# A change to a kernel

A Trainium2 kernel in raw Bass. Each change is traced through the code before it is run; then its result is given, and at the end why.

## The inputs

From the reference program:

~~~python
D_MODEL = 1024
BATCH = 1
SEQ = 256
DEPTH = 2
DEC_BATCH = 8
DEC_SEQ = 16
PAST_LEN = 512
CHUNK = 64
QBLK = 128
N_MIXERS = 2
N_MLA = (DEPTH + 1) // 2
N_RET = DEPTH // 2
MLA_HEADS = D_MODEL // 128
QK_NOPE = 128
QK_ROPE = 64
V_HEAD = 128
Q_LORA = 3 * D_MODEL // 8
KV_LORA = D_MODEL // 4
MLA_SCALE = (QK_NOPE + QK_ROPE) ** -0.5
RET_HEADS = 4
RET_DK = D_MODEL // RET_HEADS
RET_DV = 2 * D_MODEL // RET_HEADS
FFN_DIM = 256 * ((8 * D_MODEL // 3 + 255) // 256)
EPS = 1e-6
ROPE_THETA = 10000.0
kernel_name = 'mla_retention_macaron_stream_step'
_drawn_inputs = setup_inputs
def setup_inputs(seed: int = 0) -> dict:
    key = jax.random.key(seed)
    ks = iter(jax.random.split(key, 40))
    D, F = D_MODEL, FFN_DIM
    def nrm(shape, scale=1.0):
        return jax.random.normal(next(ks), shape, jnp.float32) * scale
    def gain(shape):
        return 1.0 + 0.01 * jax.random.normal(next(ks), shape, jnp.float32)
    return {
        'x_prompt': nrm((BATCH, SEQ, D)),
        'x_sample': nrm((DEC_BATCH, DEC_SEQ, D)),
        'cache_ckv': nrm((N_MLA, DEC_BATCH, PAST_LEN, KV_LORA)),
        'cache_kpe': nrm((N_MLA, DEC_BATCH, PAST_LEN, QK_ROPE)),
        'state_ret': nrm((N_RET, DEC_BATCH, RET_HEADS, RET_DK, RET_DV)),
        'norm_ffn1': gain((DEPTH, D)),
        'w_ffn1_gate': nrm((DEPTH, D, F), D ** -0.5),
        'w_ffn1_up': nrm((DEPTH, D, F), D ** -0.5),
        'w_ffn1_down': nrm((DEPTH, F, D), F ** -0.5),
        'norm_mix': gain((DEPTH, D)),
        'w_dq': nrm((N_MLA, D, Q_LORA), D ** -0.5),
        'q_norm': gain((N_MLA, Q_LORA)),
        'w_uq': nrm((N_MLA, Q_LORA, MLA_HEADS * (QK_NOPE + QK_ROPE)), Q_LORA ** -0.5),
        'w_dkv': nrm((N_MLA, D, KV_LORA + QK_ROPE), D ** -0.5),
        'kv_norm': gain((N_MLA, KV_LORA)),
        'w_uk': nrm((N_MLA, KV_LORA, MLA_HEADS, QK_NOPE), KV_LORA ** -0.5),
        'w_uv': nrm((N_MLA, KV_LORA, MLA_HEADS, V_HEAD), KV_LORA ** -0.5),
        'w_o_mla': nrm((N_MLA, MLA_HEADS * V_HEAD, D), (MLA_HEADS * V_HEAD) ** -0.5),
        'w_ret_in': nrm((N_RET, D, 2 * RET_HEADS * RET_DK + 2 * RET_HEADS * RET_DV), D ** -0.5),
        'ret_gn': gain((N_RET, RET_HEADS * RET_DV)),
        'w_ret_out': nrm((N_RET, RET_HEADS * RET_DV, D), (RET_HEADS * RET_DV) ** -0.5),
        'norm_ffn2': gain((DEPTH, D)),
        'w_ffn2_gate': nrm((DEPTH, D, F), D ** -0.5),
        'w_ffn2_up': nrm((DEPTH, D, F), D ** -0.5),
        'w_ffn2_down': nrm((DEPTH, F, D), F ** -0.5),
        'norm_final': gain((D,)),
    }
def setup_inputs(seed=0):
    import zlib
    import numpy as np
    out = dict(_drawn_inputs(seed))
    spreads = {}
    factors = {'norm_ffn1': 6.905,
     'norm_mix': 3.635,
     'q_norm': 8.0,
     'kv_norm': 5.83,
     'ret_gn': 64.0,
     'norm_ffn2': 21.911,
     'norm_final': 31.365}
    for name, (base, spread) in spreads.items():
        noise = np.random.default_rng([zlib.crc32(name.encode()), seed]).standard_normal(out[name].shape)
        drawn = base * np.exp(spread * noise) if base else spread * noise
        out[name] = jnp.asarray(drawn.astype(out[name].dtype))
    for name, factor in factors.items():
        out[name] = (out[name] * factor).astype(out[name].dtype)
    return out
~~~

## The kernel

This version passes the check below. Parts that the changes do not touch are left out, as marked.

~~~python
import math
from contextlib import ExitStack
import concourse.bass as bass
import numpy as np
from concourse import mybir
from concourse.alu_op_type import AluOpType as ALU
F32 = mybir.dt.float32
F32R = mybir.dt.float32r
ACT = mybir.ActivationFunctionType
AX = mybir.AxisListType
P = 128
D_MODEL, SEQ, DEPTH, DEC_BATCH, DEC_SEQ, PAST_LEN = 1024, 256, 2, 8, 16, 512
CHUNK, QBLK = 64, 128
MLA_HEADS, NOPE, ROPE, Q_LORA, KV_LORA = D_MODEL // 128, 128, 64, 3 * D_MODEL // 8, D_MODEL // 4
MLA_SCALE = (NOPE + ROPE) ** -0.5
# ... lines 16 to 20 left out
T = SEQ + DEC_BATCH * DEC_SEQ
TT = T // P
KD = D_MODEL // P
KF = FFN_DIM // P
KQ = Q_LORA // P
KV = KV_LORA // P
SLOT = 2 * KD * P
UQ = 2 * (NOPE + ROPE)
# ... lines 29 to 38 left out
def stream_kernel(nc, a, out):
    ctx = ExitStack()
    with ctx:
# ... lines 42 to 49 left out
        def sem(name):
            if name not in sems:
                sems[name] = ctx.enter_context(nc.semaphore(name))
            return sems[name]
# ... lines 54 to 56 left out
        RAW = sb("RAW", [P, 2, SLOT])
        WH = sb("WH", [P, 2, SLOT], F32R)
        WL = sb("WL", [P, 2, SLOT], F32R)
# ... lines 60 to 63 left out
        var = sb("var", [P, T + TT])
# ... lines 65 to 81 left out
        def load(sp, c, s, pieces):
            if not (isinstance(c, int) and c < 2):
                sp.wait_ge(lo_done, c - 1)
            for (lo, hi), src in pieces:
                dst = RAW[:, s, lo:hi].rearrange("p (k n) -> p k n", n=src.shape[2])
                sp.dma_start(dst, src).then_inc(raw_in[s], 16)
        def cuts(s, width):
            if width != KQ * UQ:
                return [(lambda W: W[:, s, 0:width], RAW[:, s, 0:width])]
            raw = RAW[:, s, 0:width].rearrange("p (c n) -> p c n", n=NOPE + ROPE)
            n = 2 * KQ * NOPE
            return [(lambda W: W[:, s, 0:n].rearrange("p (c n) -> p c n", n=NOPE), raw[:, :, 0:NOPE]),
                    (lambda W: W[:, s, n:width].rearrange("p (c n) -> p c n", n=ROPE), raw[:, :, NOPE:])]
        def split_hi(act, c, s, turn, width):
# ... lines 96 to 98 left out
            for dst, src in cuts(s, width):
                ins = act.activation(dst(WH), src, ACT.Copy)
            ins.then_inc(hi_done, 1)
        def split_lo(dve, c, s, width):
            dve.wait_ge(hi_done, c + 1)
            for dst, src in cuts(s, width):
                ins = dve.tensor_tensor(dst(WL), src, dst(WH).bitcast(F32), ALU.subtract)
            ins.then_inc(lo_done, 1)
# ... lines 107 to 114 left out
        def norm_tile_dve(dve, s, m, g):
            dve.wait_ge(sem("xh"), m + (KD * s + 1))
            dve.scalar_tensor_tensor(tile(XL, m), tile(X, m), g, tile(XH, m).bitcast(F32),
                                     ALU.mult, ALU.subtract).then_inc(sem("xl"), 1)
        def norm_sums_pool(pool, s, base=0):
            pool.wait_ge(sem(f"x_ready{s}"), base + 1)
            pool.tensor_tensor(acc[:, :], X[:, 0, :], X[:, 0, :], ALU.mult).then_inc(sem("acc"), 1)
            with pool.Fori(1, KD) as m:
                pool.wait_ge(sem(f"x_ready{s}"), m + (base + 1))
                pool.wait_ge(sem("acc"), m + KD * s)
                pool.tensor_tensor(sq[:, 0, :], tile(X, m), tile(X, m), ALU.mult).then_inc(sem("sq"), 1)
                pool.wait_ge(sem("sq"), m + (KD - 1) * s)
                pool.tensor_tensor(acc[:, :], acc[:, :], sq[:, 0, :], ALU.add).then_inc(sem("acc"), 1)
# ... lines 128 to 134 left out
        def norm_root_dve(dve, s, columns=slice(0, T + TT)):
            dve.wait_ge(sem("sum_done"), s + 1)
            dve.tensor_scalar(var[:, columns], norm_ps[:, columns], 1.0 / D_MODEL, EPS, ALU.mult, ALU.add)\
               .then_inc(sem("var_done"), 1)
            dve.wait_ge(sem("var_done"), 2 * s + 1)
            dve.reciprocal(var[:, columns], var[:, columns]).then_inc(sem("var_done"), 1)
        def norm_root_act(act, s, columns=slice(0, T + TT)):
            act.wait_ge(sem("var_done"), 2 * s + 2)
            act.activation(rsb[:, columns], var[:, columns], ACT.Sqrt).then_inc(sem("rs"), 1)
# ... lines 144 to 183 left out
        def start_pool(pool):
            pool.memset(ones[:, :], 1.0).then_inc(sem("ones_set"), 1)
            for k in range(1, KD):
                pool.wait_ge(sem("sq"), k)
                pool.wait_ge(sem("acc"), k)
                pool.tensor_tensor(acc[:, :], acc[:, :], (sq[:, 0, :], upd[:, :])[k % 2], ALU.add).then_inc(sem("acc"), 1)
# ... lines 190 to 201 left out
        class Ffn:
# ... lines 203 to 309 left out
            def dve(self, dve):
                def gate_pair(i, widths):
                    for j in (0, 1):
# ... lines 313 to 316 left out
                        dve.tensor_tensor(gs[:, j, :], gate_ps[j][:, 0:T], rsb[:, 0:T], ALU.mult).then_inc(self.scaled, 1)
                        dve.wait_ge(self.silu_done, n + (self.n0 + 1))
                        dve.wait_ge(multiplied, c + 1)
                        dve.tensor_tensor(au[:, j, :], up_ps[j][:, 0:T], si[:, j, :], ALU.mult).then_inc(self.act_done, 1)
# ... lines 321 to 333 left out
                def down_pair(i, widths):
                    for q in (0, 1):
                        m = 2 * i + q
                        c = down(m, widths[q])
                        dve.scalar_tensor_tensor(upd[:, :], down_ps[q][:, 0:T], 0.5, rsb[:, 0:T], ALU.mult, ALU.mult)\
                           .then_inc(self.upd_done, 1)
                        dve.wait_ge(self.upd_done, m + (self.m0 + 1))
                        dve.tensor_tensor(tile(X, m), tile(X, m), upd[:, :], ALU.add).then_inc(self.x_ready, 1)
# ... lines 342 to 379 left out
        def end_dve(dve):
# ... lines 381 to 383 left out
            for t in (0, 2):
                dve.tensor_scalar(ytok[:, t, :], ytok[:, t, :], rsb[:, T + t:T + t + 1], None, ALU.mult).then_inc(sem("y_done0"), 1)
        def end_sp(sp):
            for t in range(TT):
                sp.wait_ge(sem(f"y_done{t % 2}"), t // 2 + 1)
                dst = out["y_prompt"][0, t * P:(t + 1) * P, :] if t < SEQ // P else \
                    out["y_sample"].rearrange("b s d -> (b s) d")
                sp.dma_start(dst, ytok[:, t, :]).then_inc(sem("stored"), 16)
# ... lines 392 to 396 left out
        LR = KV_LORA + ROPE
        with ExitStack() as r:
            mtab = sb("mtab", [P, P + 2 * T], F32, r)
            rot, mcos, msin = mtab[:, 0:P], mtab[:, P:P + T], mtab[:, P + T:P + 2 * T]
# ... lines 401 to 403 left out
            qp = sb("qp", [ROPE, MLA_HEADS, T], F32, r)
            ckvT = sb("ckvT", [P, KV, T], F32, r)
            kpT = sb("kpT", [ROPE, T], F32, r)
# ... lines 407 to 409 left out
            wukT = sb("wukT", [P, MLA_HEADS, KV_LORA], F32, r)
            qps = sb("qps", [ROPE, DEC_BATCH, MLA_HEADS, DEC_SEQ], F32, r)
            lat = sb("lat", [P, KV, DEC_BATCH, MLA_HEADS, DEC_SEQ], F32, r)
            with ExitStack() as r1:
# ... lines 414 to 417 left out
                pe_raw = sb("pe_raw", [P, T], F32, r1)
                pe_cos = sb("pe_cos", [P, T], F32, r1)
                pe_sin = sb("pe_sin", [P, T], F32, r1)
                rq = sb("rq", [P, T], F32, r1)
                rkv = sb("rkv", [P, T], F32, r1)
                acc_q = sb("acc_q", [P, T], F32, r1)
                acc_kv = sb("acc_kv", [P, T], F32, r1)
            with ExitStack() as r2:
                NCB = 4
                cc = sb("cc", [P, NCB, NC, KV_LORA], F32, r2)
                cp = sb("cp", [P, NCB, NC, ROPE], F32, r2)
                stat = sb("stat", [P, 2, 8], F32, r2)
                with ExitStack() as r3:
                    val = sb("val", [P, NP, D_MODEL], F32, r3)
# ... lines 432 to 438 left out
        class Mla:
# ... lines 440 to 450 left out
            def sp(self, sp):
# ... lines 452 to 460 left out
                sp.dma_start(mtab[:, :], a["c_mla"]).then_inc(sem("mtab_in"), 16)
# ... lines 462 to 471 left out
            def sp_attention(self, sp):
                sp.wait_ge(multiplied, self.c0 + 7)
                sp.wait_ge(sem("m_rope"), 3 + 3 * 4)
                for b in range(DEC_BATCH):
                    if b == NCB:
                        for t in range(TT):
                            sp.wait_ge(sem("m_tok"), t + 1)
                            for o, n, lo, hi in (("ckv", KV_LORA, 0, KV_LORA), ("kpe", ROPE, KV_LORA, LR)):
                                if t < SEQ // P:
                                    dst = out[f"new_{o}_prompt"][0, 0, t * P:(t + 1) * P, :]
                                else:
                                    dst = out[f"new_{o}_sample"][0].rearrange("b s d -> (b s) d")
                                sp.dma_start(dst, tok[:, t, lo:hi]).then_inc(sem("stored"), 16)
# ... lines 485 to 490 left out
            def pe(self, pe):
# ... lines 492 to 513 left out
                pe.wait_ge(sem("m_proj"), 2)
                projection(2, KD, XH, XL, two, False, q_sum)
                def rotate(n):
                    pe.wait_ge(sem("m_proj"), 6 + 3 * n)
                    if n == 0:
                        pe.wait_ge(sem("mtab_in"), 16)
                    if n >= 1:
                        pe.wait_ge(sem("m_turn_read"), n)
                    pe.matmul(misc_ps[:, 0:T], rot, pe_raw[:, :], start=True, stop=True).then_inc(sem("m_turned"), 1)
                for g in range(4):
                    q, s = 3 + g, (c0 + 3 + g) % 2
                    pe.wait_ge(lo_done, c0 + q + 1)
                    for part in range(3):
                        ps = (gate_ps, up_ps, down_ps)[part][q % 2]
                        def w(Wt, k):
                            lo = (2 * k + part if part < 2 else 2 * KQ + k) * P
                            return Wt[:, s, lo:lo + P]
                        pe.wait_ge(sem("m_proj"), self.proj_before(g, part))
                        if part == 1:
                            rotate(g)
                        if part == 1 and g == 0:
                            pe.wait_ge(sem("m_acc_kv"), KV)
                            pe.wait_ge(sem("m_var_q"), 1)
                            pe.matmul(norm_ps[:, 0:T], ones[:, :], acc_kv[:, :], start=True, stop=True).then_inc(sem("m_sskv"), 1)
                        for k in range(KQ):
                            if g == 0 and part == 0:
                                pe.wait_ge(sem("m_cql"), k + 1)
                            mm = product(pe, ps[:, 0:T], w, k, cqh[:, k, :], cql[:, k, :], k == 0, k == KQ - 1)
                        mm.then_inc(multiplied if part == 2 else sem("m_part0"), 1)
                rotate(4)
                self.pe_prompt(pe)
                self.pe_sample(pe)
                for g in range(KD // 2):
                    q = 7 + g
                    pe.wait_ge(lo_done, c0 + q + 1)
                    s = (c0 + q) % 2
                    if g >= 2:
                        pe.wait_ge(sem(f"x_ready{self.s + 1}"), 2 * g - 2)
                    for part, ps in enumerate((gate_ps[g % 2], up_ps[g % 2])):
                        def w(W, k):
                            return two(W[:, s, :], part, k)
                        for k in range(KD):
                            if g == 0 and part == 0:
                                pe.wait_ge(sem("m_ol"), MLA_HEADS + k // 4 + 1)
                            mm = product(pe, ps[:, 0:T], w, k, XH[:, k, :], XL[:, k, :], k == 0, k == KD - 1)
                        mm.then_inc(multiplied if part else sem("m_o_part0"), 1)
            def proj_before(self, g, part):
                if g == 0:
                    return (3, 4, 1)[part]
                if g == 1:
                    return (5, 6, 1)[part]
                return 6 + 3 * (g - 2) + part + 1
            def pe_prompt(self, pe):
                pe.wait_ge(sem("wuk_in"), 16)
                pe.wait_ge(sem("wuv_in"), 16)
                pe.wait_ge(sem("m_proj"), 6 + 12)
                for i, ps in enumerate((gate_ps[0], gate_ps[1], up_ps[0], up_ps[1])):
                    for e in range(2):
                        for t in range(KV):
                            h = 2 * i + e
                            mm = pe.transpose(ps[:, (e * KV + t) * P:(e * KV + t + 1) * P],
# ... lines 575 to 583 stand in the diff
                    mm.then_inc(sem("m_val"), 1)
                for t in range(TT):
                    ps = down_ps[t % 2]
                    pe.wait_ge(sem("m_val_out"), t + 1 if t < 2 else 2)
                    if t == 2:
                        pe.wait_ge(sem("m_tok"), 1)
                    for k in range(KV):
                        pe.transpose(ps[:, k * P:(k + 1) * P], ckvT[:, k, t * P:(t + 1) * P], ident[:, :])
                    pe.transpose(ps[:, KV_LORA:LR], kpT[:, t * P:(t + 1) * P], ident[0:ROPE, 0:ROPE]).then_inc(sem("m_tok_turned"), 1)
                def keys(h):
                    if h == 0:
                        pe.wait_ge(sem("m_wukT_out"), 4)
                    if h >= 2:
                        pe.wait_ge(sem("m_kn"), h - 1)
                    for t in range(KV):
                        mm = pe.matmul(gate_ps[h % 2][:, 0:SEQ], wuk[:, t, h * P:(h + 1) * P], ckvT[:, t, 0:SEQ],
                                       start=(t == 0), stop=(t == KV - 1))
                    mm.then_inc(sem("m_keys"), 1)
                def scores(h):
# ... lines 603 to 608 stand in the diff
                    at = 0
                    for blk in range(NP):
                        n, q0 = (blk + 1) * QBLK, blk * QBLK
                        pe.matmul(ps[:, at:at + n], qn[:, h, q0:q0 + QBLK], kn[:, h % 2, 0:n], start=True, stop=False)
                        pe.matmul(ps[:, at + n - CHUNK:at + n], mask_q[:, :], mask_k[:, :], start=False, stop=False,
                                  skip_group_check=True)
                        mm = pe.matmul(ps[:, at:at + n], qp[:, h, q0:q0 + QBLK], kpT[:, 0:n], start=False, stop=True)
                        at += n
                    mm.then_inc(sem("m_scores"), 1)
                def turn(h):
                    pe.wait_ge(sem("m_pr"), 2 * (h + 1))
                    if h < 2:
                        pe.wait_ge(sem("m_tok"), TT)
                    if h >= 2:
                        pe.wait_ge(sem("m_prT"), h - 1)
                    for i in range(SC // P):
                        mm = pe.transpose(down_ps[h % 2][:, i * P:(i + 1) * P], pr[:, h % 2, i * P:(i + 1) * P], ident[:, :])
                    mm.then_inc(sem("m_prTurned"), 1)
                def mix(h):
                    ps = (norm_ps, misc_ps)[h % 2]
                    pe.wait_ge(sem("m_prT"), h + 1)
                    if h < 2:
                        pe.wait_ge(sem("m_val_out"), 4)
                    if h >= 2:
                        pe.wait_ge(sem("m_ol"), h - 1)
                    at = 0
                    for blk in range(NP):
                        for k in range(blk + 1):
                            mm = pe.matmul(ps[:, blk * QBLK:(blk + 1) * QBLK], val[:, k, h * P:(h + 1) * P],
                                           prT[:, h % 2, at:at + P], start=(k == 0), stop=(k == blk))
                            at += P
                    mm.then_inc(sem("m_mixed"), 1)
                def sample_queries(i):
                    ps = (gate_ps[0], gate_ps[1], up_ps[0], up_ps[1])[i]
                    if i == 0:
                        pe.wait_ge(sem("m_kn"), MLA_HEADS)
                    if i == 2:
                        pe.wait_ge(sem("m_exp"), 2 * MLA_HEADS)
                    for t in range(KV):
                        for e in range(2):
                            h = 2 * i + e
                            mm = pe.matmul(ps[:, (t * 2 + e) * P:(t * 2 + e + 1) * P], wukT[:, h, t * P:(t + 1) * P],
# ... lines 651 to 664 left out
            def pe_sample(self, pe):
                def turn_cache(b):
# ... lines 667 to 672 left out
                    for t, ps in enumerate((gate_ps[0], gate_ps[1], up_ps[0])):
                        for k in range(NC):
                            if t < KV:
                                mm = pe.transpose(ps[:, k * P:(k + 1) * P], cc[:, b % NCB, k, t * P:(t + 1) * P], ident[:, :])
                            else:
                                mm = pe.transpose(ps[0:ROPE, k * P:(k + 1) * P], cp[:, b % NCB, k, :], ident[:, :])
                        mm.then_inc(sem("m_cturned"), 1)
                def scores(b):
# ... lines 681 to 688 left out
                    for ps, n, ks in ((up_ps[1], PAST_LEN, [kt[:, b % 2, 0, :], kt[:, b % 2, 1, :], kt[0:ROPE, b % 2, 2, :]]),
                                      (down_ps[0], DEC_SEQ, [ckvT[:, 0, new], ckvT[:, 1, new], kpT[:, new]])):
# ... lines 691 to 695 left out
                    pe.wait_ge(sem("m_ps"), b + 1)
                    if b == 0:
                        pe.wait_ge(sem("m_ol"), MLA_HEADS)
                    if b >= 1:
                        pe.wait_ge(sem("m_psT"), 2 * b)
                    for k in range(NC + 1):
                        ps = down_ps[1][:, k * P:(k + 1) * P] if k < NC else norm_ps[:, 0:P]
                        mm = pe.transpose(ps, ps_[:, b % 2, k * P:(k + 1) * P], ident[:, :])
                    mm.then_inc(sem("m_psTurned"), 1)
                def mix(b):
                    pe.wait_ge(sem("m_psT"), 2 * (b + 1))
                    if b >= 1:
                        pe.wait_ge(sem("m_olat"), b)
                    for t in range(KV):
                        for k in range(NC + 1):
                            lhs = cc[:, b % NCB, k, t * P:(t + 1) * P] if k < NC else tok[:, TT - 1, t * P:(t + 1) * P]
                            mm = pe.matmul(misc_ps[:, t * P:(t + 1) * P], lhs, psT[:, b % 2, k * P:(k + 1) * P],
                                           start=(k == 0), stop=(k == NC))
                    mm.then_inc(sem("m_smixed"), 1)
                for i in range(DEC_BATCH + 2):
                    if i >= 2:
                        turn(i - 2)
                    if 0 <= i - 1 < DEC_BATCH:
                        scores(i - 1)
                    if i < DEC_BATCH:
                        turn_cache(i)
                    if i >= 2:
                        mix(i - 2)
                pe.wait_ge(sem("m_olat"), DEC_BATCH)
                for i, ps in enumerate(down_ps):
                    for e in range(4):
                        h = 4 * i + e
                        for t in range(KV):
                            mm = pe.matmul(ps[:, e * P:(e + 1) * P], wuv[:, t, h * P:(h + 1) * P], lat[:, t, :, h, :],
                                           start=(t == 0), stop=(t == KV - 1))
                    mm.then_inc(sem("m_vout"), 1)
            def act(self, act):
                for q in range(3):
                    if q == 2:
                        act.wait_ge(sem("m_var_q"), 2)
                        act.activation(rq[:, :], var[:, 0:T], ACT.Sqrt).then_inc(sem("m_rq"), 1)
                    self.look_act(act, q)
# ... lines 738 to 750 stand in the diff
                for t in range(TT):
                    act.wait_ge(sem("m_tok_turned"), t + 1)
                    act.activation(tok[:, t, :], down_ps[t % 2][:, 0:LR], ACT.Copy).then_inc(sem("m_tok"), 1)
                def sample_queries(i):
                    act.wait_ge(sem("m_qlat"), i + 1)
                    ps = (gate_ps[0], gate_ps[1], up_ps[0], up_ps[1])[i]
                    for t in range(KV):
                        act.activation(lat[:, t, :, 2 * i:2 * i + 2, :].rearrange("p b e q -> p e b q"),
                                       ps[:, t * 2 * P:(t + 1) * 2 * P].rearrange("p (e b q) -> p e b q", e=2, b=DEC_BATCH),
                                       ACT.Copy).then_inc(sem("m_lat"), 1)
                for i in range(MLA_HEADS + 3):
                    if i == MLA_HEADS + 2:
                        for j in range(4):
                            sample_queries(j)
                    if i < MLA_HEADS:
                        act.wait_ge(sem("m_keys"), i + 1)
                        if i >= 2:
                            act.wait_ge(sem("m_scores"), i - 1)
                        act.activation(kn[:, i % 2, :], gate_ps[i % 2][:, 0:SEQ], ACT.Copy).then_inc(sem("m_kn"), 1)
                    h = i - 3
                    if h >= 0:
                        act.wait_ge(sem("m_mixed"), h + 1)
                        act.activation(XH[:, h, 0:SEQ], (norm_ps, misc_ps)[h % 2][:, 0:SEQ], ACT.Copy).then_inc(sem("m_oh"), 1)
                    h = i - 2
                    if 0 <= h < MLA_HEADS:
                        act.wait_ge(sem("m_prTurned"), h + 1)
                        if h >= 2:
                            act.wait_ge(sem("m_mixed"), h - 1)
                        act.activation(prT[:, h % 2, :], down_ps[h % 2][:, 0:SC], ACT.Copy).then_inc(sem("m_prT"), 1)
                    h = i - 1
                    if 0 <= h < MLA_HEADS:
                        act.wait_ge(sem("m_negmax"), h + 1)
                        if h >= 2:
                            act.wait_ge(sem("m_prTurned"), h - 1)
                        at = 0
                        for blk in range(NP):
                            n = (blk + 1) * QBLK
                            act.activation(pr[:, h % 2, at:at + n], up_ps[h % 2][:, at:at + n], ACT.Exp,
                                           bias=stat[:, h % 2, 2 + blk:3 + blk], scale=MLA_SCALE,
                                           accum_out=stat[:, h % 2, 4 + blk:5 + blk]).then_inc(sem("m_exp"), 1)
                            at += n
                for i in range(DEC_BATCH + 2):
# ... lines 793 to 804 left out
                                       accum_out=stat[:, b % 2, 4:5]).then_inc(sem("m_sexp"), 1)
                        at = PAST_LEN + b * DEC_SEQ
                        act.activation(ps_[:, b % 2, at:at + DEC_SEQ], down_ps[0][:, 0:DEC_SEQ], ACT.Exp,
                                       bias=stat[:, b % 2, 2:3], scale=MLA_SCALE,
                                       accum_out=stat[:, b % 2, 5:6]).then_inc(sem("m_sexp"), 1)
                    b = i
                    if b < DEC_BATCH:
                        for t in range(KV):
                            act.wait_ge(sem("m_cturned"), 3 * b + t + 1)
                            if b >= 2:
                                act.wait_ge(sem("m_sscores"), b - 1)
                            act.activation(kt[:, b % 2, t, :], gate_ps[t][:, :], ACT.Copy).then_inc(sem("m_kt_act"), 1)
                for i in range(2):
                    act.wait_ge(sem("m_vout"), i + 1)
                    act.activation(XH[:, 4 * i:4 * i + 4, SEQ:T], down_ps[i][:, :].rearrange("p (h n) -> p h n", h=4),
                                   ACT.Copy).then_inc(sem("m_oh"), 1)
                for q in range(7, 6 + KD // 2):
                    self.look_act(act, q)
                act.wait_ge(sem("stored"), 16 * 2 * TT)
                act.wait_ge(multiplied, self.c0 + self.N_CHUNKS)
                for m in range(KD):
                    norm_tile_act(act, self.s + 1, m, gain(KD * (self.s + 1) + m))
                self.look_act(act, 6 + KD // 2)
                norm_root_act(act, self.s + 1)
            def dve(self, dve):
                c0 = self.c0
                dve.wait_ge(sem("rs"), self.s + 1)
                targets = [cq[:, 0, :], cq[:, 1, :], cq[:, 2, :], ckv[:, 0, :], ckv[:, 1, :], pe_raw[:, :]]
                def root(ss, name, n):
                    dve.wait_ge(sem(ss), 1)
                    dve.tensor_scalar(var[:, 0:T], norm_ps[:, 0:T], 1.0 / n, EPS, ALU.mult, ALU.add).then_inc(sem(name), 1)
                    dve.wait_ge(sem(name), 1)
                    dve.reciprocal(var[:, 0:T], var[:, 0:T]).then_inc(sem(name), 1)
                for q in range(3):
                    for part in range(2):
                        t = 2 * q + part
                        if t == 5:
                            root("m_ssq", "m_var_q", Q_LORA)
                        dve.wait_ge(*((multiplied, c0 + q + 1) if part else (sem("m_part0"), q + 1)))
                        dve.tensor_tensor(targets[t], (gate_ps, up_ps)[part][q % 2][:, 0:T], rsb[:, 0:T], ALU.mult)\
                           .then_inc(sem("m_proj"), 1)
                    self.look_dve(dve, q)
                    for t in ((0, 1), (2,), ())[q]:
# ... lines 848 to 883 stand in the diff
                    if h >= 0:
                        dve.wait_ge(sem("m_oh"), h + 1)
                        dve.tensor_tensor(XL[:, h, 0:SEQ], (norm_ps, misc_ps)[h % 2][:, 0:SEQ], XH[:, h, 0:SEQ].bitcast(F32),
                                          ALU.subtract).then_inc(sem("m_ol"), 1)
                    h = i - 1
                    if 0 <= h < MLA_HEADS:
                        dve.wait_ge(sem("m_scores"), h + 1)
                        at = 0
                        for blk in range(NP):
                            n = (blk + 1) * QBLK
                            dve.tensor_reduce(stat[:, h % 2, blk:blk + 1], up_ps[h % 2][:, at:at + n], AX.X, ALU.max)\
                               .then_inc(sem("m_max"), 1)
                            at += n
                        dve.wait_ge(sem("m_max"), 2 * (h + 1))
                        dve.tensor_scalar(stat[:, h % 2, 2:4], stat[:, h % 2, 0:2], -MLA_SCALE, None, ALU.mult)\
                           .then_inc(sem("m_negmax"), 1)
                        dve.wait_ge(sem("m_exp"), 2 * (h + 1))
                        dve.reciprocal(stat[:, h % 2, 6:8], stat[:, h % 2, 4:6]).then_inc(sem("m_inv"), 1)
                        dve.wait_ge(sem("m_inv"), h + 1)
                        at = 0
                        for blk in range(NP):
                            n = (blk + 1) * QBLK
                            dve.tensor_scalar(pr[:, h % 2, at:at + n], pr[:, h % 2, at:at + n], stat[:, h % 2, 6 + blk:7 + blk],
                                              None, ALU.mult).then_inc(sem("m_pr"), 1)
                            at += n
                for i in range(DEC_BATCH + 2):
                    b = i - 1
                    if 0 <= b < DEC_BATCH:
                        st = stat[:, b % 2, :]
                        dve.wait_ge(sem("m_sscores"), b + 1)
                        dve.tensor_reduce(st[:, 0:1], up_ps[1][:, :], AX.X, ALU.max).then_inc(sem("m_smax"), 1)
                        dve.tensor_reduce(st[:, 1:2], down_ps[0][:, 0:DEC_SEQ], AX.X, ALU.max).then_inc(sem("m_smax"), 1)
                        dve.wait_ge(sem("m_smax"), 3 * b + 2)
                        dve.tensor_tensor(st[:, 3:4], st[:, 0:1], st[:, 1:2], ALU.max).then_inc(sem("m_smax"), 1)
                        dve.wait_ge(sem("m_smax"), 3 * b + 3)
                        dve.tensor_scalar(st[:, 2:3], st[:, 3:4], -MLA_SCALE, None, ALU.mult).then_inc(sem("m_snegmax"), 1)
                        dve.wait_ge(sem("m_sexp"), 2 * (b + 1))
                        dve.tensor_tensor(st[:, 6:7], st[:, 4:5], st[:, 5:6], ALU.add).then_inc(sem("m_sinv"), 1)
                        dve.wait_ge(sem("m_sinv"), 2 * b + 1)
                        dve.reciprocal(st[:, 7:8], st[:, 6:7]).then_inc(sem("m_sinv"), 1)
                        dve.wait_ge(sem("m_sinv"), 2 * b + 2)
                        dve.tensor_scalar(ps_[:, b % 2, :], ps_[:, b % 2, :], st[:, 7:8], None, ALU.mult).then_inc(sem("m_ps"), 1)
                    b = i
                    if b < DEC_BATCH:
                        dve.wait_ge(sem("m_cturned"), 3 * b + 3)
                        if b >= 2:
                            dve.wait_ge(sem("m_sscores"), b - 1)
                        dve.tensor_copy(kt[0:ROPE, b % 2, KV, :], up_ps[0][0:ROPE, :]).then_inc(sem("m_kt_dve"), 1)
                    b = i - 2
                    if b >= 0:
                        dve.wait_ge(sem("m_smixed"), b + 1)
                        dve.tensor_copy(lat[:, :, b, :, :].rearrange("p t h q -> p t (h q)"),
                                        misc_ps[:, 0:KV * P].rearrange("p (t n) -> p t n", t=KV))\
                           .then_inc(sem("m_olat"), 1)
                for i in range(2):
                    dve.wait_ge(sem("m_oh"), MLA_HEADS + i + 1)
                    dve.tensor_tensor(XL[:, 4 * i:4 * i + 4, SEQ:T], down_ps[i][:, :].rearrange("p (h n) -> p h n", h=4),
                                      XH[:, 4 * i:4 * i + 4, SEQ:T].bitcast(F32), ALU.subtract).then_inc(sem("m_ol"), 1)
                for g in range(KD // 2):
                    for part in range(2):
                        m = 2 * g + part
                        dve.wait_ge(*((multiplied, c0 + 7 + g + 1) if part else (sem("m_o_part0"), g + 1)))
                        dve.tensor_tensor(X[:, m, :], X[:, m, :], (gate_ps, up_ps)[part][g % 2][:, 0:T], ALU.add)\
                           .then_inc(sem(f"x_ready{self.s + 1}"), 1)
                    if g < KD // 2 - 1:
                        self.look_dve(dve, 7 + g)
                dve.wait_ge(sem("stored"), 16 * 2 * TT)
                for m in range(KD):
                    norm_tile_dve(dve, self.s + 1, m, gain(KD * (self.s + 1) + m))
                self.look_dve(dve, 6 + KD // 2)
                norm_root_dve(dve, self.s + 1)
            def pool(self, pool):
                pool.wait_ge(multiplied, self.c0)
                pool.memset(mask_q[:, :], 0.0).then_inc(sem("m_mask"), 1)
                pool.memset(mask_k[:, :], -1e30).then_inc(sem("m_mask"), 1)
                pool.wait_ge(sem("m_mask"), 2)
                pool.memset(mask_q[:, 0:CHUNK], 1.0).then_inc(sem("m_mask"), 1)
                for name, src, n, total, ready in (("q", cq, KQ, acc_q, 0), ("kv", ckv, KV, acc_kv, KQ)):
                    for t in range(n):
                        pool.wait_ge(sem("m_proj"), ready + t + 1)
                        if t:
                            pool.wait_ge(sem(f"m_acc_{name}"), t)
                        dst = sq[:, 0, :] if t else total[:, :]
                        pool.tensor_tensor(dst, src[:, t, :], src[:, t, :], ALU.mult)\
                            .then_inc(sem(f"m_sq_{name}" if t else f"m_acc_{name}"), 1)
# ... lines 969 to 974 stand in the diff
                for b in range(DEC_BATCH):
                    if b == 0:
                        pool.wait_ge(sem("m_prT"), MLA_HEADS)
                        pool.wait_ge(sem("m_ol"), MLA_HEADS)
                    if b >= 2:
                        pool.wait_ge(sem("m_psTurned"), b - 1)
                    pool.memset(ps_[:, b % 2, NEW], 0.0).then_inc(sem("m_zero"), 1)
                norm_sums_pool(pool, self.s + 1)
        HV, E, D = RET_DV, RET_DV // P, RET_DK // P
        PAIR = 2 * DEC_SEQ
        PAIRS = DEC_BATCH // 2
        N_NEW = D * (DEC_BATCH + 1)
        HC = 4 * P + P + 8
        DECAY, XI, ZETA = slice(0, 4 * P), slice(4 * P, 5 * P), 5 * P
        G16 = ZETA + 4
        with ExitStack() as r:
            rtab = sb("rtab", [P, 2, T], F32, r)
            rturn = sb("rturn", [P, 2, T], F32, r)
            hc = sb("hc", [P, HC], F32, r)
            rot4 = sb("rot4", [P, 4, T], F32, r)
            qT = sb("qT", [P, D, T], F32, r)
            kT = sb("kT", [P, D, T], F32, r)
            kz = sb("kz", [P, 4, RET_DK], F32, r)
            vt = sb("vt", [P, TT, HV], F32, r)
            gt = sb("gt", [P, 2, T], F32, r)
            sg = sb("sg", [P, E, T], F32, r)
            at_ = sb("at_", [P, 4 * P], F32, r)
            qz = sb("qz", [P, D, DEC_BATCH * PAIR], F32, r)
            st = sb("st", [P, DEC_BATCH, D, HV], F32, r)
            mark = sb("mark", [P, 5], F32, r)
            nsp = sb("nsp", [P, D, HV], F32, r)
            on = sb("on", [P, TT, HV], F32, r)
            rst = sb("rst", [P, 3, 4], F32, r)
            zf = sb("zf", [P, 2, T], F32, r)
            zh = sb("zh", [P, E, T], F32R, r)
            zl = sb("zl", [P, E, T], F32R, r)
        class Retention:
            PER = 8
            STORES = (16 * PAIRS, 16 * (PAIRS + 1))
            def __init__(self, s, c0):
                self.s, self.c0 = s, c0
                self.stored = (sem("r_stored0"), sem("r_stored1"))
# ... lines 1017 to 1197 left out
            def act_head(self, act, h):
# ... lines 1199 to 1228 left out
                act.activation(rst[:, 2, 0:TT], rst[:, 1, 0:TT], ACT.Sqrt).then_inc(sem("r_root"), 1)
# ... lines 1230 to 1243 left out
            def dve(self, dve):
                dve.wait_ge(sem("rs"), self.s + 1)
                for i in range(2):
                    dve.wait_ge(self.stored[i], 16)
                    ins = dve.tensor_tensor(rturn[:, i, :], rtab[:, i, :], rsb[:, 0:T], ALU.mult)
                    ins.then_inc(sem("r_rturn"), 1)
# ... lines 1250 to 1259 left out
            def dve_head(self, dve, h):
# ... lines 1261 to 1263 left out
                for i in range(2):
# ... lines 1265 to 1268 left out
                    dve.tensor_tensor(rot4[:, 0, :], x1[:, 0:T], cos, ALU.mult).then_inc(sem("r_rot"), 1)
                    dve.tensor_tensor(rot4[:, 1, :], x1[:, 0:T], sin, ALU.mult).then_inc(sem("r_rot"), 1)
                    dve.wait_ge(multiplied, c + (i + 1))
                    dve.tensor_tensor(rot4[:, 2, :], x2[:, 0:T], sin, ALU.mult).then_inc(sem("r_rot"), 1)
                    dve.tensor_tensor(rot4[:, 3, :], x2[:, 0:T], cos, ALU.mult).then_inc(sem("r_rot"), 1)
# ... lines 1274 to 1277 left out
                dve.tensor_tensor(at_[:, :], self.SCORES[:, :], hc[:, DECAY], ALU.mult).then_inc(sem("r_at"), 1)
                self.look_dve(dve, h, 3)
                dve.wait_ge(sem("r_sq"), TT * h + TT)
                dve.tensor_scalar(rst[:, 1, 0:TT], rst[:, 0, 0:TT], 1.0 / HV, EPS, ALU.mult, ALU.add).then_inc(sem("r_var"), 1)
                dve.wait_ge(sem("r_var"), 2 * h + 1)
                dve.reciprocal(rst[:, 1, 0:TT], rst[:, 1, 0:TT]).then_inc(sem("r_var"), 1)
                def gate(e):
# ... lines 1285 to 1290 left out
                    dve.tensor_tensor(gt[:, e % 2, :], self.G_BANKS[e][:, 0:T], rsb[:, 0:T], ALU.mult).then_inc(sem("r_gt"), 1)
                def new_states(part):
                    odd, d = part // D, part % D
                    dve.wait_ge(sem("r_new"), (4 + D) * h + (part + 1))
                    for j in range(PAIRS):
                        n = PAIRS * part + j
                        old = st[:, 2 * j + odd, d, :]
                        dve.scalar_tensor_tensor(old, old, hc[:, G16:G16 + 1], self.NEW_BANKS[n][:, :],
                                                 ALU.mult, ALU.add).then_inc(sem("r_ns"), 1)
                def z(e):
# ... lines 1301 to 1304 left out
                    dve.scalar_tensor_tensor(zf[:, e % 2, :], self.TURNED_O[e][:, 0:T], gains[:, bass.ds(E * h + (RET_GAIN + e), 1)],
                                             sg[:, e, :], ALU.mult, ALU.mult).then_inc(sem("r_z"), 1)
# ... lines 1307 to 1328 left out
                for m, ps in enumerate(self.OUT_BANKS):
# ... lines 1330 to 1333 left out
                    dve.tensor_tensor(X[:, m, :], X[:, m, :], ps[:, 0:T], ALU.add).then_inc(self.x_done, 1)
# ... lines 1335 to 1339 left out
            def pool(self, pool):
# ... lines 1341 to 1347 left out
                def wait_at_mark(i, count, value):
                    pool.wait_ge(count, value)
                    pool.tensor_tensor(mark[:, i:i + 1], ones[:, 0:1], ones[:, 0:1], ALU.mult).then_inc(sem("r_mark"), 1)
                with pool.Fori(0, RET_HEADS) as h:
# ... lines 1352 to 1356 left out
                    for i, dst in enumerate((qT, kT)):
                        pool.wait_ge(sem("r_rot"), 8 * h + (4 * i + 4))
                        pool.tensor_tensor(dst[:, 0, :], rot4[:, 0, :], rot4[:, 2, :], ALU.subtract).then_inc(sem("r_T"), 1)
                        pool.tensor_tensor(dst[:, 1, :], rot4[:, 1, :], rot4[:, 3, :], ALU.add).then_inc(sem("r_T"), 1)
                        if i == 0:
                            pool.wait_ge(sem("r_hc_in"), 16 * h + 16)
                            pool.wait_ge(sem("r_T"), 4 * h + 2)
                            for d in range(D):
                                def runs(x, n):
                                    return x.rearrange("p (j e n) -> p j e n", e=n, n=DEC_SEQ)
                                pool.tensor_tensor(runs(qz[:, d, :], 4)[:, :, 0:4:3, :], runs(qT[:, d, SEQ:T], 2),
                                                   runs(hc[:, XI], 2), ALU.mult).then_inc(sem("r_qz"), 1)
# ... lines 1369 to 1416 left out
def constants():
# ... lines 1418 to 1423 left out
    turn, half = np.zeros((P, P), f), ROPE // 2
    for base in range(0, P, ROPE):
# ... lines 1426 to 1428 left out
    cos, sin = angles(ROPE)
# ... lines 1430 to 1450 left out
OUTPUTS = [("y_prompt", (1, SEQ, D_MODEL)), ("y_sample", (DEC_BATCH, DEC_SEQ, D_MODEL)),
           ("new_ckv_prompt", (1, 1, SEQ, KV_LORA)), ("new_kpe_prompt", (1, 1, SEQ, ROPE)),
           ("new_state_prompt", (1, 1, RET_HEADS, RET_DK, RET_DV)),
           ("new_ckv_sample", (1, DEC_BATCH, DEC_SEQ, KV_LORA)), ("new_kpe_sample", (1, DEC_BATCH, DEC_SEQ, ROPE)),
# ... lines 1455 to 1467 left out
~~~

## The check

Each version is built for the chip and then run in the instruction-level simulator with its race detector on. The run must end, and the outputs must be finite and agree with the reference within bounds. A version can fail by a data race, a semaphore race, a deadlock, NaN or inf, wrong values, a read of memory that it has not written, or a refusal by the build. The simulator fills memory that was never written with NaN and refuses most reads of bytes that still belong to an earlier tile.

## Change 1, to the kernel above

~~~diff
--- before.py
+++ after.py
@@ -575,9 +575,11 @@
                                               wuk[:, t, h * P:(h + 1) * P], ident[:, :])
                     mm.then_inc(sem("m_wukT"), 1)
                 pe.wait_ge(sem("m_ckvT"), KV)
-                pe.wait_ge(sem("m_rope"), 3 + 3 * 4)
+                pe.wait_ge(sem("m_rope"), 3)
                 for i, ps in enumerate((down_ps[0], down_ps[1], norm_ps, misc_ps)):
                     kt_, half = i // 2, i % 2
+                    if i == 3:
+                        pe.wait_ge(sem("m_turn_read"), 5)
                     for t in range(KV):
                         mm = pe.matmul(ps[:, 0:512], ckvT[:, t, kt_ * P:(kt_ + 1) * P],
                                        wuv[:, t, half * 512:(half + 1) * 512], start=(t == 0), stop=(t == KV - 1))
@@ -603,6 +605,7 @@
                     pe.wait_ge(sem("m_kn"), h + 1)
                     if h == 0:
                         pe.wait_ge(sem("m_mask"), 3)
+                        pe.wait_ge(sem("m_rope"), 3 + 3 * 4)
                     if h >= 2:
                         pe.wait_ge(sem("m_exp"), 2 * (h - 1))
                     ps = up_ps[h % 2]
@@ -738,13 +741,15 @@
                     for t in ((0, 1), (2,), ())[q]:
                         act.wait_ge(sem("m_proj"), t + 1)
                         act.activation(cqh[:, t, :], cq[:, t, :], ACT.Copy, scale=gain(Q_GAIN + t)).then_inc(sem("m_cqh"), 1)
-                act.wait_ge(sem("m_var_kv"), 2)
-                act.activation(rkv[:, :], var[:, 0:T], ACT.Sqrt).then_inc(sem("m_rkv"), 1)
                 for q in range(3, 7):
                     self.look_act(act, q)
+                    if q == 3:
+                        act.wait_ge(sem("m_var_kv"), 2)
+                        act.activation(rkv[:, :], var[:, 0:T], ACT.Sqrt).then_inc(sem("m_rkv"), 1)
                 for i, ps in enumerate((gate_ps[0], gate_ps[1], up_ps[0], up_ps[1])):
                     act.wait_ge(sem("m_wukT"), i + 1)
                     act.activation(wukT[:, 2 * i:2 * i + 2, :].rearrange("p h n -> p (h n)"), ps[:, :], ACT.Copy).then_inc(sem("m_wukT_out"), 1)
+                act.wait_ge(sem("m_rope"), 3 + 3 * 4)
                 for i, ps in enumerate((down_ps[0], down_ps[1], norm_ps, misc_ps)):
                     act.wait_ge(sem("m_val"), i + 1)
                     act.activation(val[:, i // 2, (i % 2) * 512:(i % 2 + 1) * 512], ps[:, :], ACT.Copy).then_inc(sem("m_val_out"), 1)
@@ -848,36 +853,34 @@
                         dve.wait_ge(sem("m_cqh"), t + 1)
                         dve.scalar_tensor_tensor(cql[:, t, :], cq[:, t, :], gain(Q_GAIN + t), cqh[:, t, :].bitcast(F32),
                                                  ALU.mult, ALU.subtract).then_inc(sem("m_cql"), 1)
-                def rope(n, outs):
+                def turned_by_sin(n):
                     if n == 0:
                         dve.wait_ge(sem("mtab_in"), 16)
-                    dve.wait_ge(sem("m_proj"), 6 + 3 * n)
+                    else:
+                        dve.wait_ge(sem("m_rope"), 3 * n)
                     dve.wait_ge(sem("m_turned"), n + 1)
                     dve.tensor_tensor(pe_sin[:, :], misc_ps[:, 0:T], msin, ALU.mult).then_inc(sem("m_turn_read"), 1)
-                    dve.tensor_tensor(pe_cos[:, :], pe_raw[:, :], mcos, ALU.mult).then_inc(sem("m_rope"), 1)
-                    dve.wait_ge(sem("m_turn_read"), n + 1)
-                    dve.wait_ge(sem("m_rope"), 3 * n + 1)
-                    for lo, dst in outs:
-                        ins = dve.tensor_tensor(dst, pe_cos[lo:lo + ROPE, :], pe_sin[lo:lo + ROPE, :], ALU.add)
-                        ins.then_inc(sem("m_rope"), 1 if len(outs) == 2 else 2)
-                rope(0, [(ROPE, kpT[:, :])])
+                turned_by_sin(0)
                 dve.wait_ge(sem("m_rq"), 1)
-                root("m_sskv", "m_var_kv", KV_LORA)
                 for g in range(4):
                     q = 3 + g
                     for part in range(3):
                         dve.wait_ge(*((multiplied, c0 + q + 1) if part == 2 else (sem("m_part0"), 3 + 2 * g + part + 1)))
+                        if part == 2:
+                            dve.wait_ge(sem("m_rope"), 3 * g + 1)
                         dst = qn[:, 2 * g + part, :] if part < 2 else pe_raw[:, :]
                         dve.tensor_tensor(dst, (gate_ps, up_ps, down_ps)[part][q % 2][:, 0:T], rq[:, :], ALU.mult)\
                            .then_inc(sem("m_proj"), 1)
                     if g < 3:
                         self.look_dve(dve, q)
                     if g == 0:
+                        root("m_sskv", "m_var_kv", KV_LORA)
+                    turned_by_sin(g + 1)
+                    if g == 1:
                         dve.wait_ge(sem("m_rkv"), 1)
                         for t in range(KV):
                             dve.scalar_tensor_tensor(ckvT[:, t, :], ckv[:, t, :], gain(KV_GAIN + t), rkv[:, :],
                                                      ALU.mult, ALU.mult).then_inc(sem("m_ckvT"), 1)
-                    rope(g + 1, [(0, qp[:, 2 * g, :]), (ROPE, qp[:, 2 * g + 1, :])])
                 self.look_dve(dve, 6)
                 for i in range(MLA_HEADS + 3):
                     h = i - 3
@@ -969,6 +972,19 @@
                         if t:
                             pool.wait_ge(sem(f"m_sq_{name}"), t)
                             pool.tensor_tensor(total[:, :], total[:, :], sq[:, 0, :], ALU.add).then_inc(sem(f"m_acc_{name}"), 1)
+                for n in range(5):
+                    outs = [(0, qp[:, 2 * n - 2, :]), (ROPE, qp[:, 2 * n - 1, :])] if n else [(ROPE, kpT[:, :])]
+                    if n == 0:
+                        pool.wait_ge(sem("mtab_in"), 16)
+                    else:
+                        pool.wait_ge(sem("m_rope"), 3 * n)
+                    pool.wait_ge(sem("m_proj"), 6 + 3 * n)
+                    pool.tensor_tensor(pe_cos[:, :], pe_raw[:, :], mcos, ALU.mult).then_inc(sem("m_rope"), 1)
+                    pool.wait_ge(sem("m_rope"), 3 * n + 1)
+                    pool.wait_ge(sem("m_turn_read"), n + 1)
+                    for lo, dst in outs:
+                        pool.tensor_tensor(dst, pe_cos[lo:lo + ROPE, :], pe_sin[lo:lo + ROPE, :], ALU.add)\
+                            .then_inc(sem("m_rope"), 1 if len(outs) == 2 else 2)
                 pool.wait_ge(sem("m_rope"), 3 + 3 * 4)
                 pool.tensor_copy(qps[:, :, :, :], qp[:, :, SEQ:T].rearrange("p h (b q) -> p b h q", b=DEC_BATCH))\
                     .then_inc(sem("m_qps"), 1)
~~~

### Trace

1. The hunks in order.
- `pe_prompt`: the `m_rope` wait before the `val` matmuls drops from 15 to 3; `m_turn_read` ≥ 5 is added before `misc_ps` (i = 3).
- `scores`: h = 0 gains `m_rope` ≥ 15.
- `act`: the `rkv` Sqrt moves behind `look_act(act, 3)`; `m_rope` ≥ 15 is added before the `val` copies.
- `dve`: `rope` shrinks to `turned_by_sin` (`pe_sin`, `misc_ps`); the kv `root` moves to the end of g = 0, `ckvT` to g = 1; part 2 waits on `m_rope` ≥ 3g + 1.
- `pool`: takes the `pe_cos` product and the adds into `kpT` and `qp`.

2. Are the new GpSimd operands legal? `pe_cos`, `pe_raw`, `pe_sin`, `mtab`, `qp` and `kpT` are all `sb(...)` tensors, so none is in PSUM. The adds read `pe_cos[lo:lo + ROPE]` and `pe_sin[lo:lo + ROPE]`, which start at the same partition. With `lo = ROPE` the inputs are partitions 64 to 127 and the output (`kpT`, `qp[:, 2n - 1]`, ROPE = 64 partitions) is 0 to 63. The Trainium skill, GPSIMD Engine Reference, describes each core as working on its own 16 partitions; whether the build refuses an output that starts elsewhere, the Trainium skill does not say. That stays open as a risk of refusal.

3. Counts of `m_rope`, now all from GpSimd. For n = 0: cos gives 1, the single add gives +2, total 3. For n = 1: 4, 5, 6. For n = 4: 13, 14, 15. The total 15 equals `3 + 3 * 4`. The queue waits for 3n + 1 before the adds and for 3n before the next cos, so the values 3n and 3n + 1 each have one meaning; 3n + 2 is never awaited.

4. `pe_raw`. DVE writes it at `m_proj` = 6 (t = 5), then 9, 12, 15, 18 (part 2 of g = 0..3). The pool reads it after `m_proj` ≥ 6 + 3n: 6, 9, ..., 18. Can DVE overwrite it early? Part 2 of g waits `m_rope` ≥ 3g + 1, the cos of n = g: 1 for g = 0, 10 for g = 3. The other reader, `rotate(g)`, is covered because `turned_by_sin(g)` waits `m_turned` ≥ g + 1 earlier on the DVE queue. Both readers are ahead of the write.

5. `pe_sin` and `pe_cos`. The adds of n wait `m_turn_read` ≥ n + 1, raised by the `pe_sin` write. The next write, `turned_by_sin(n + 1)`, waits `m_rope` ≥ 3(n + 1), both adds complete. `pe_cos` of n + 1 waits for the same value on the pool queue. At n = 4 the waits are 12 and `m_turn_read` ≥ 5.

6. `var`. The q Sqrt reads it and raises `m_rq`; `dve.wait_ge(sem("m_rq"), 1)` still precedes the kv `root`. ACT reads it after `m_var_kv` ≥ 2, and `ckvT` waits `m_rkv` ≥ 1. `norm_ps` from `m_sskv` is next written at `val` i = 2, behind `m_ckvT` ≥ KV, which follows the root's read.

7. Does the reordering form a cycle? The bodies of `look_act` and `look_dve` are left out, so which chunk they split is not visible. From the printed waits: PE g needs `lo_done` ≥ c0 + q + 1, and `look_dve(dve, 3)` runs after DVE's part 2 of g = 0, so it cannot be chunk 3 itself but a later one. The kv root follows `look_dve(3)`, which needs `look_act(3)`; ACT now waits `m_var_kv` after `look_act(3)`, which is the matching order. `m_sskv` comes from PE g = 0 part 1. `turned_by_sin(1)` needs `rotate(1)` at PE g = 1 part 1: `m_proj` ≥ 9 and `m_turn_read` ≥ 1, both already issued by DVE, plus `m_rope` ≥ 3, which needs only `m_proj` ≥ 6 and `m_turn_read` ≥ 1. `m_rkv` at g = 1 needs only the root. ACT's `m_rope` ≥ 15 depends on `rotate(4)`, issued before `pe_prompt`. The printed waits all resolve.

8. `misc_ps`. The old wait for 15 implied the last DVE read of the bank. The new `m_turn_read` ≥ 5 at i = 3 is raised by exactly that read. `down_ps[0]` and `down_ps[1]` were last read at `m_proj` 15 and 18 (q = 5 uses bank 1, q = 6 bank 0); `pe.wait_ge(sem("m_proj"), 6 + 12)` covers both.

9. `kpT` and `qp`. The `kpT` transposes sit behind `m_rope` ≥ 3, the completion of the n = 0 add. `scores(0)` reads `qp` after 15, and later heads follow on the same queue.

10. Aliased bytes: `r1` (`pe_*`, `rq`, `rkv`, `acc_*`, and lines 414 to 417, left out) is closed before `r2` opens, so `cc`, `cp`, `stat` and the `r3` tensors can reuse its bytes. `cc` and `cp` loads stay behind `sp.wait_ge(sem("m_rope"), 3 + 3 * 4)`. `val` copies are behind the new ACT wait, and so is every later ACT write (`tok`, `kn`, `prT`, `pr`). `stat` is written by DVE after `m_scores` ≥ 1, behind the new wait in `scores`. Was `ckv` fully read by then? `m_rope` = 15 needs `m_turn_read` = 5, issued on DVE after the `ckvT` writes, and `m_val` needs `m_ckvT` ≥ 2 directly. The ACT write right before the new wait is to `wukT`, allocated in `r`, outside `r1`. The allocation of `mask_q` and `mask_k` is left out; their memsets keep their place.

11. DVE neighbours. The removed adds were the ones at partitions 64 to 127. `turned_by_sin` has one PSUM input and one SBUF input; the `ckvT` instructions have two SBUF inputs both starting at partition 0. The hang in the Trainium skill, VectorE: DVE Perf Modes, needs two SBUF inputs in different quadrants, which is not the case here. `turned_by_sin(1)` reads `misc_ps` right after the root's reciprocal on `var`; the bytes are disjoint.

12. Pool neighbours. The loop follows the last `acc_kv` add, which touches `acc_kv` and `sq`, disjoint from `pe_cos`. For n ≥ 1 the two adds run with no wait between them, but they write `qp[:, 2n - 2]` and `qp[:, 2n - 1]` and only read shared inputs. The `qps` copy waits for 15.

13. Weighing. No race, cycle or unwritten read follows from the printed lines. The riskiest new access is ACT's write of `val` over `r1` bytes while the pool may still read `pe_cos` and `pe_sin`; `act.wait_ge(sem("m_rope"), 3 + 3 * 4)` closes it. The open items are the partition-shifted GpSimd add of step 2, a possible refusal, and below it the unseen look-ahead bodies of step 7. The forecast is a pass.

Verdict before the run: it passes the check (chance of passing: 70 in 100).

### Result

The version passed the check.

## Why change 1 passed

A near version failed with a data race:

~~~text
RaceCondition: Single-core race (core 0)
WRITE(val) without proper synchronization with prior op READ(pe_sin) which is Pool instruction #53, but this WRITE is only synchronized with Pool instructions through #48.
Prior Instruction I-642 :  PL TensorTensor out=[dt.float32@qp_set+2688:[[3072, 64], [1, 384]]] in=[dt.float32@pe_cos_set+24576:[[384, 64], [1, 384]], dt.float32@pe_sin_set+24576:[[384, 64], [1, 384]]] op=AluOpType.add  update:S[m_rope]++1
Current Instruction I-1103 : ACT Activation wait:S[m_val]>=1 out=[dt.float32@val_set:[[2048, 128], [1, 512]]] in=[dt.float32@bank4_set:[[512, 128], [1, 512]], 0, 1, 0] func=ActivationFunctionType.Copy  update:S[m_val_out]++1
~~~

From that version to this one:

~~~diff
--- before.py
+++ after.py
@@ -750,4 +750,5 @@
                     act.wait_ge(sem("m_wukT"), i + 1)
                     act.activation(wukT[:, 2 * i:2 * i + 2, :].rearrange("p h n -> p (h n)"), ps[:, :], ACT.Copy).then_inc(sem("m_wukT_out"), 1)
+                act.wait_ge(sem("m_rope"), 3 + 3 * 4)
                 for i, ps in enumerate((down_ps[0], down_ps[1], norm_ps, misc_ps)):
                     act.wait_ge(sem("m_val"), i + 1)
~~~

The weak place is the lowered wait in `pe_prompt`. Before the change, `pe.wait_ge(sem("m_rope"), 3 + 3 * 4)` stood ahead of the `val` matmuls, so `m_val` ≥ 1 implied that every rope add had completed. That alone protected ACT's copy into `val`. The message shows `val` reusing bytes of `pe_sin`; in the code, `r1` closes before `r2` and `r3` open.

With the wait at 3, `m_val` ≥ 1 no longer covers the last adds. The near version failed there. I-1103, the first `val` copy, waits only on `m_val>=1`. I-642 is the Pool add into `qp` from partitions 64 to 127 (input offset 24576 = 64 × 384; output offset 2688 = 7 × 384, head 7), the last add, which brings `m_rope` to 15. The message has the write ordered only through Pool #48, while the read is #53.

The added `act.wait_ge(sem("m_rope"), 3 + 3 * 4)` holds the copy until that add completes.

The rule: a write over reused bytes, by another engine than the last reader's, needs a semaphore path from the last reader's completion. The Trainium skill, Trainium Architecture — The Big Picture, says engines synchronize only through semaphores; the pair comes from the message. Behaviour on a chip: not run.

The trace in hindsight. Two sentences slip against the code, neither bearing on the result. Step 11 places the removed DVE adds at partitions 64 to 127, while four of the nine (`lo = 0`, into `qp[:, 2 * g, :]`) read partitions 0 to 63. Step 8 lists the banks in swapped order: `down_ps[1]` is last read at `m_proj` 15 and `down_ps[0]` at 18, as its own parenthesis says. Step 10 decided it: it tied `val` to the bytes of `r1` and named the ACT wait for `m_rope` ≥ 15; step 13 ranked this the riskiest access, the pair in the message. The counts of steps 3 and 4 hold on recount (total 15; `m_proj` 6, 9, 12, 15, 18). Step 7 guessed at the left-out `look_act` and `look_dve` bodies; step 10 leaned on left-out allocations (`ckv`, `tok`, `kn`, `pr`, `prT`, the masks). The pass settles both doubts of step 13: the build accepts the GpSimd add from partitions 64 to 127 into 0 to 63, and the reordering does not deadlock in the simulator. That add on a chip is not run.

To carry over. When a semaphore wait is lowered or moved later, list every downstream write that was ordered only through it, including writes by other engines into buffers that reuse a closed scope's bytes. Check that each still has a semaphore path from the last reader's completion.
